# A change to a kernel

A Trainium2 kernel in Tile. Each change is traced through the code before it is run; then its result is given, and at the end why.

## The inputs

From the reference program:

~~~python
D_MODEL = 1024
BATCH = 1
SEQ = 1024
DEPTH = 2
HEAD_DIM = 64
N_HEADS = D_MODEL // HEAD_DIM
N_KV_HEADS = 4
GROUP = N_HEADS // N_KV_HEADS
HQ = N_HEADS * HEAD_DIM
HKV = N_KV_HEADS * HEAD_DIM
N_A_LAYERS = DEPTH // 2
N_B_LAYERS = DEPTH - N_A_LAYERS
SWA_WINDOW = 128
Q_BLOCK = 128
N_BRANCH = 3
CMP_LEN = 32
CMP_STRIDE = 16
CMP_HIDDEN = 256
SEL_BLOCK = 64
SEL_TOP = 8
SEL_FORCE_LOCAL = 2
SEL_CHUNK = 32
NSA_WINDOW = 512
NUM_BUCKETS = 32
MAX_DISTANCE = 128
EPS = 1e-6
NEG = -1e30
FORCE_BONUS = 1e6
A_IN = 2 * HQ + 2 * HKV
B_IN = HQ + N_BRANCH * N_HEADS + N_BRANCH * HQ
kernel_name = "yoco_swa_sink_nsa_hybrid"
_drawn_inputs = setup_inputs
def setup_inputs(seed: int = 0) -> dict:
    key = jax.random.key(seed)
    ks = jax.random.split(key, 24)
    f32 = jnp.float32
    nrm = lambda k, shape, s: jax.random.normal(k, shape, f32) * s
    return {
        "x": nrm(ks[0], (BATCH, SEQ, D_MODEL), 1.0),
        "rel_table": nrm(ks[1], (NUM_BUCKETS, N_HEADS), 0.5),
        "a_norm": 1.0 + nrm(ks[2], (N_A_LAYERS, D_MODEL), 0.02),
        "a_w_in": nrm(ks[3], (N_A_LAYERS, D_MODEL, A_IN), D_MODEL ** -0.5),
        "a_q_gain": 1.0 + nrm(ks[4], (N_A_LAYERS, HEAD_DIM), 0.02),
        "a_k_gain": 1.0 + nrm(ks[5], (N_A_LAYERS, HEAD_DIM), 0.02),
        "a_sink": nrm(ks[6], (N_A_LAYERS, N_HEADS), 1.0),
        "a_w_out": nrm(ks[7], (N_A_LAYERS, HQ, D_MODEL), HQ ** -0.5),
        "kv_norm": 1.0 + nrm(ks[8], (D_MODEL,), 0.02),
        "kv_w": nrm(ks[9], (D_MODEL, 2 * N_BRANCH * HKV), D_MODEL ** -0.5),
        "kv_k_gain": 1.0 + nrm(ks[10], (N_BRANCH, HEAD_DIM), 0.02),
        "cmp_k_pos": nrm(ks[11], (CMP_LEN, HEAD_DIM), 0.1),
        "cmp_k_w1": nrm(ks[12], (CMP_LEN * HEAD_DIM, CMP_HIDDEN), (CMP_LEN * HEAD_DIM) ** -0.5),
        "cmp_k_w2": nrm(ks[13], (CMP_HIDDEN, HEAD_DIM), CMP_HIDDEN ** -0.5),
        "cmp_v_pos": nrm(ks[14], (CMP_LEN, HEAD_DIM), 0.1),
        "cmp_v_w1": nrm(ks[15], (CMP_LEN * HEAD_DIM, CMP_HIDDEN), (CMP_LEN * HEAD_DIM) ** -0.5),
        "cmp_v_w2": nrm(ks[16], (CMP_HIDDEN, HEAD_DIM), CMP_HIDDEN ** -0.5),
        "b_norm": 1.0 + nrm(ks[17], (N_B_LAYERS, D_MODEL), 0.02),
        "b_w_in": nrm(ks[18], (N_B_LAYERS, D_MODEL, B_IN), D_MODEL ** -0.5),
        "b_q_gain": 1.0 + nrm(ks[19], (N_B_LAYERS, HEAD_DIM), 0.02),
        "b_w_out": nrm(ks[20], (N_B_LAYERS, HQ, D_MODEL), HQ ** -0.5),
    }
def setup_inputs(seed=0):
    import zlib
    import numpy as np
    out = dict(_drawn_inputs(seed))
    spreads = {}
    factors = {'a_norm': 8.0,
     'a_q_gain': 8.0,
     'a_k_gain': 8.0,
     'a_sink': 7.599,
     'kv_norm': 8.0,
     'kv_k_gain': 8.0,
     'cmp_k_pos': 8.0,
     'cmp_v_pos': 13.44,
     'b_norm': 8.0,
     'b_q_gain': 8.0}
    for name, (base, spread) in spreads.items():
        noise = np.random.default_rng([zlib.crc32(name.encode()), seed]).standard_normal(out[name].shape)
        drawn = base * np.exp(spread * noise) if base else spread * noise
        out[name] = __import__('jax').numpy.asarray(drawn.astype(out[name].dtype))
    for name, factor in factors.items():
        out[name] = (out[name] * factor).astype(out[name].dtype)
    return out
~~~

## The kernel

This version passes the check below. Parts that the changes do not touch are left out, as marked.

~~~python
import math
from contextlib import ExitStack
import numpy as np
import concourse.bass as bass
import concourse.tile as tile
from concourse import mybir
from concourse._compat import with_exitstack
F32 = mybir.dt.float32
F32R = mybir.dt.float32r
I32 = mybir.dt.int32
AF = mybir.ActivationFunctionType
ALU = mybir.AluOpType
# ... lines 13 to 15 left out
P = 128
S = 1024
D = 1024
NT = S // P
KC = D // P
NH = 16
NKV = 4
GRP = NH // NKV
HD = 64
# ... lines 25 to 27 left out
VW = 512
VOFF = 144
HW = 273
QW = 1072
CW = 268
ENC = 2048
def _bcast(ap, n, axis):
    shape = list(ap.shape)
    return ap.unsqueeze(axis).to_broadcast(shape[:axis] + [n] + shape[axis:])
def weave(lists):
    order = sorted(((k + 0.5) / len(x), z, k) for z, x in enumerate(lists) for k in range(len(x)))
    for _, z, k in order:
        lists[z][k]()
def pipeline(units):
    depth = len(units[0])
    for t in range(len(units) + depth - 1):
        weave([units[t - s][s] for s in range(depth - 1, -1, -1) if 0 <= t - s < len(units)])
class Trunk:
# ... lines 46 to 49 left out
        self.turn = 0
        self.small = ctx.enter_context(tc.tile_pool(name="small", bufs=1))
        self.st = ctx.enter_context(tc.tile_pool(name="st", bufs=3))
        self.ps = ctx.enter_context(tc.tile_pool(name="ps", bufs=4, space=PSUM))
        self.dram = ctx.enter_context(tc.tile_pool(name="dram", bufs=1, space=DRAM))
    def mm(self, name):
        return self.ps.tile([P, 512], F32, tag="mm", name=name)
    def tp(self, name):
        return self.ps.tile([P, 512], F32, tag="tp", name=name, bufs=2)
    def ob(self, name):
        return self.ps.tile([P, 512], F32, tag="ob", name=name, bufs=2)
    def copy(self, out, in_):
        self.flip ^= 1
        if self.flip:
            self.nc.scalar.copy(out, in_)
        else:
            self.nc.vector.tensor_copy(out, in_)
# ... lines 67 to 69 left out
        v.tensor_scalar(x, ss, scale, EPS, op0=ALU.mult, op1=ALU.add)
# ... lines 71 to 75 left out
        for _ in range(3):
# ... lines 77 to 80 left out
    def split(self, hi, lo, src, scale=None, lo_engine=None):
        nc = self.nc
        if scale is None:
            nc.scalar.copy(hi, src)
            (lo_engine or nc.vector).tensor_tensor(lo, src, hi.bitcast(F32), op=ALU.subtract)
        else:
            nc.scalar.activation(hi, src, AF.Copy, scale=scale)
            nc.vector.scalar_tensor_tensor(
                lo, src, scale, hi.bitcast(F32), op0=ALU.mult, op1=ALU.subtract
            )
    def load_w(self, w, c0, n, name, kt=8, r0=0):
        out = []
        for q in range(kt // 4):
            stg = self.wp.tile([P, 4, CW], F32, tag="stage", name=f"sg_{name}_{q}", bufs=2)
            self.nc.sync.dma_start(
                stg[:, :, :n],
# ... lines 97 to 103 stand in the diff
        h, o = divmod(i, 4)
        mm = self.nc.tensor.matmul
        for k in range(KC):
            xh, xl = (xt[h][:, z, k, o * P : (o + 1) * P] for z in (0, 1))
            wh, wl = (w[k // 4][:, z, k % 4, :n] for z in (0, 1))
            mm(ps[:, :n], xh, wh, start=(k == 0), stop=False)
            mm(ps[:, :n], xh, wl, start=False, stop=False)
            mm(ps[:, :n], xl, wh, start=False, stop=(k == KC - 1))
    def proj_feat(self, ps, xt, h, w, c):
        mm = self.nc.tensor.matmul
        for k in range(KC):
            xh, xl = (xt[h][:, z, k, :] for z in (0, 1))
            wh, wl = (w[k // 4][:, z, k % 4, c : c + P] for z in (0, 1))
            mm(ps, wh, xh, start=(k == 0), stop=False)
            mm(ps, wl, xh, start=False, stop=False)
# ... lines 119 to 146 stand in the diff
        self.valid0 = c[:, 2 * P + 64 : 2 * P + 65]
# ... lines 148 to 186 stand in the diff
        src = bass.AP(
            tensor=self.vecd.tensor, offset=self.vecd.offset, ap=[[1, P], [VW, NH], [1, HW]]
        )
        self.nc.sync.dma_start(h, src)
        return h
    def headnorm(self, pool, raw, nh, name):
        sq = pool.tile([P, nh * HD], F32, tag="sq", name=f"sq_{name}", bufs=1)
        self.nc.gpsimd.tensor_tensor(sq[:, : nh * HD], raw, raw, op=ALU.mult)
        ss = self.st.tile([P, NH], F32, tag="hs", name=f"hs_{name}")
        self.nc.vector.tensor_reduce(
            ss[:, :nh], sq[:, : nh * HD].rearrange("p (h d) -> p h d", d=HD), axis=AX.X, op=ALU.add
        )
        return self.rsqrt(ss[:, :nh], nh, 1.0 / HD, name)
    def dup(self, pool, raw, rs, nh, name, db=2):
        kd = pool.tile([P, 4, 2, HD], F32, tag="dup", name=f"dup_{name}", bufs=db)
        src = _bcast(raw.rearrange("p (h d) -> p h d", d=HD), 2, 2)
# ... lines 203 to 218 stand in the diff
            dst[HD:], src[HD:], gain[HD:], dst[HD:].bitcast(F32), op0=ALU.mult, op1=ALU.subtract
        )
    def query_tile(self, pool, raw, rs, h, gain, name):
        nc = self.nc
        kd = self.dup(pool, raw[:, h * 256 : (h + 1) * 256], rs[:, 4 * h : 4 * h + 4], 4, name, 1)
# ... lines 224 to 232 left out
    def pv_steps(self, pool, get, v, h, blocks, name):
# ... lines 234 to 236 left out
        def transpose(j):
            _, p = get()
            t = self.tp(f"pt_{name}_{j}")
            for z, g in enumerate((0, 2, 1, 3)):
                nc.tensor.transpose(t[:, z * P : (z + 1) * P], p[:, g, j * P : (j + 1) * P], self.ident)
            pt = pool.tile([P, 512], F32, tag="pt", name=f"pts_{name}_{j}", bufs=4)
            self.evac(pt, t)
            pts[j] = pt
        def product(j):
            o, _ = get()
            pt = pts.pop(j)
            for z in (0, 1):
                nc.tensor.matmul(
                    o[z * HD : (z + 1) * HD, :256],
                    v[:, blocks[j], h * HD : (h + 1) * HD],
                    pt[:, z * 256 : (z + 1) * 256],
                    start=(j == 0),
                    stop=(j == n - 1),
                )
        def step(j):
            def run():
                if j < n:
                    transpose(j)
                if j:
                    product(j - 1)
# ... lines 262 to 268 stand in the diff
            self.nc.vector.tensor_copy(out, in_)
    def z_chunk(self, pool, xt, w, c, ud, name):
        nc = self.nc
        for h in range(2):
            ps = self.mm(f"z_{name}_{h}")
            self.proj_feat(ps, xt, h, w, c)
            t = pool.tile([P, 512], F32, tag="zt", name=f"zt_{name}_{h}", bufs=2)
            nc.scalar.activation(t, ps, AF.Tanh, scale=0.5)
            u = pool.tile([P, 512], F32, tag="zu", name=f"zu_{name}_{h}", bufs=2)
            nc.vector.scalar_tensor_tensor(u, t, 1.0, ps, op0=ALU.add, op1=ALU.mult)
# ... lines 279 to 301 stand in the diff
        )
    def layer_a(self, qg):
        nc, tc, a = self.nc, self.tc, self.a
        self.uza = self.dram.tile([NT, NKV, P, 2, P], F32, name="uza")
        kv = tc.tile_pool(name="akv", bufs=1)
        kvp = kv.__enter__()
        kst = kvp.tile([P, NKV, S], F32R, name="akst")
        v = kvp.tile([P, NT, NKV * HD], F32, name="av")
        rs = []
# ... lines 311 to 339 stand in the diff
                for i in range(NT):
                    ps = self.mm(f"aq_{c}_{i}")
                    self.proj_tok(ps, xt, i, w, 256)
                    self.copy(q[i][:, c * 256 : (c + 1) * 256], ps[:, :256])
            for i in range(NT):
# ... lines 345 to 352 left out
        gt = []
        with tc.tile_pool(name="a2", bufs=2, side="right") as p2:
            dd = p2.tile([P, NH, 2 * P], F32, name="dda", bufs=1)
            with tc.tile_pool(name="hk", bufs=1, side="right") as ph:
# ... lines 357 to 369 left out
    def attn_a(self, pool, i, h, q, rs, kst, v, dd, gt, qg):
# ... lines 371 to 373 left out
        b0 = max(0, i - 1)
# ... lines 375 to 380 left out
            def run():
                if j == 0:
                    c["p"] = pool.tile([P, GRP, 256], F32, tag="p", name=f"p_{nm}", bufs=3)
                    c["mx"] = self.st.tile([P, GRP], F32, tag="mx", name=f"mx_{nm}")
                p, mx = c["p"], c["mx"]
                s = self.mm(f"s_{nm}_{j}")
                for z in range(2):
                    g = 2 * j + z
                    out = s[:, z * 256 : z * 256 + n]
                    self.qk(out, c["q"], g, kst[:, h, b0 * P : b0 * P + n])
                    nc.vector.tensor_tensor_reduce(
                        p[:, g, :n], out, dd[:, 4 * h + g, 256 - n :], 1.0, NEG, ALU.add, ALU.max, mx[:, g : g + 1]
                    )
# ... lines 394 to 400 left out
            es = self.st.tile([P, GRP], F32, tag="es", name=f"es_{nm}")
# ... lines 402 to 407 left out
        def scale():
            p, es, sums = c["p"], c["es"], c["sums"]
            nc.vector.tensor_tensor(sums, sums, es, op=ALU.add)
            r = self.st.tile([P, GRP], F32, tag="r", name=f"r_{nm}")
            nc.vector.reciprocal(r, sums)
            nc.vector.tensor_scalar(r, r, 0.5, None, op0=ALU.mult)
            for g in range(GRP):
                self.weigh(p[:, g, :n], r[:, g : g + 1], n, g < 2)
        def get():
            if "o" not in c:
                c["o"] = self.ob(f"o_{nm}")
            return c["o"], c["p"]
        def close():
            if gt[i] is None:
                gt[i] = qg.tile([P, KC, P], F32, tag="qg", name=f"ag_{i}")
# ... lines 423 to 425 left out
        pv = self.pv_steps(pool, get, v, h, list(range(b0, i + 1)), nm)
        return [[prep], [scores(0), scores(1), soft, scale], pv + [close]]
    def weigh(self, p, r, n, pool):
        if pool:
            self.nc.gpsimd.tensor_tensor(p, p, r.to_broadcast([P, n]), op=ALU.mult)
        else:
            self.nc.vector.tensor_scalar(p, p, r, None, op0=ALU.mult)
    def mid(self, gt, xt, pm):
# ... lines 434 to 461 stand in the diff
        nc.sync.dma_start(pt, pos.rearrange("(m t) d -> m (t d)", t=2))
        t = self.tp(f"pos_{name}")
        nc.tensor.transpose(t[:, :16], pt, self.ident[:16, :16])
        self.split(e[:, 0, ENC : ENC + 16], e[:, 1, ENC : ENC + 16], t[:, :16])
        nc.vector.memset(e[:, :, ENC + 16 :].bitcast(F32), 0.0)
        ph = [self.mm(f"hid_{name}_{c}") for c in range(2)]
        mm = nc.tensor.matmul
        for q in range(4):
            w = self.load_w(w1, 0, 256, f"{name}w{q}", kt=4, r0=q * 512)[0]
            for c in range(2):
                for kk in range(4):
                    k = 4 * q + kk
                    eh, el = (e[:, z, k : k + 8 * 257 + 1 : 8] for z in (0, 1))
                    wh, wl = (w[:, z, kk, c * P : (c + 1) * P] for z in (0, 1))
# ... lines 476 to 479 left out
        for c in range(2):
# ... lines 481 to 484 left out
            th = pool.tile([P, 256], F32, tag="th", name=f"th_{name}_{c}", bufs=2)
            nc.scalar.activation(th, hb, AF.Tanh, scale=0.5)
            u = pool.tile([P, 256], F32, tag="cu", name=f"cu_{name}_{c}", bufs=2)
            nc.vector.scalar_tensor_tensor(u, th, 1.0, hb, op0=ALU.add, op1=ALU.mult)
            us.append(u)
# ... lines 490 to 500 stand in the diff
        for z in range(2):
            r = slice(z * HD, (z + 1) * HD)
            sv = t[r].rearrange("p (h c z) -> p z h c", h=NKV, z=2)[:, z]
            dst = [
                e[r, y, :ENC].rearrange("p (h c) -> p h c", h=NKV)[:, :, i * 64 : (i + 1) * 64] for y in (0, 1)
            ]
            self.split(dst[0], dst[1], sv)
    def shared_kv(self, xt, kp, p1):
        nc, tc, a = self.nc, self.tc, self.a
        kw = a["kv_w"]
        self.kc = kp.tile([P, NKV, HD], F32R, name="kc")
        self.vbd = kp.tile([P, NKV, P], F32, name="vbd")
        self.ks = kp.tile([P, NKV, S], F32R, name="ks")
# ... lines 514 to 528 stand in the diff
                for c in range(2):
                    nc.tensor.matmul(
# ... lines 531 to 537 stand in the diff
            t = self.tp("ckt")
            for m in range(2):
                nc.tensor.transpose(t[:, m * P : (m + 1) * P], kd[:, m].rearrange("p a d -> p (a d)"), self.ident)
            self.key_stack(self.kc, t[:, :256].rearrange("p (h c) -> p h c", h=NKV), self.kg[0])
            us, w2 = self.compress(p1, a["cmp_v_w1"], a["cmp_v_w2"], a["cmp_v_pos"], es[1], "cv")
# ... lines 543 to 550 left out
                        )
            nc.vector.memset(self.vbd, 0.0)
            for z in range(2):
                r = slice(z * HD, (z + 1) * HD)
# ... lines 555 to 584 stand in the diff
            nc.vector.tensor_copy(k, r)
            rs.append(k)
            gl = self.small.tile([P, 3, NH], F32, tag="gl", name=f"gl_{i}", bufs=NT)
            gf = gl.rearrange("p b h -> p (b h)")
            nc.scalar.activation(gf, q[i][:, D:], AF.Tanh, scale=0.5)
            nc.vector.tensor_scalar(gf, gf, 0.25, 0.25, op0=ALU.mult, op1=ALU.add)
            gates.append(gl)
        self.uzb = self.dram.tile([NT, NKV, P, 6, P], F32, name="uzb")
        for b in range(3):
            for c in range(4):
# ... lines 595 to 601 stand in the diff
        banks = [nb] if nb <= 4 else [nb // 2, nb - nb // 2]
        n = nb * P
        c = {"reg": 0}
        def scores(g):
            def run():
# ... lines 607 to 638 left out
        def soft():
            negm = self.st.tile([P, GRP], F32, tag="negm", name=f"negm_{nm}")
            nc.vector.tensor_reduce(negm, c["mx"][:, :, : c["reg"]], axis=AX.X, op=ALU.max, negate=True)
            c["sums"] = self.st.tile([P, GRP], F32, tag="sums", name=f"sums_{nm}")
            for g in range(GRP):
                self.softmax_rows(c["p"], n, negm, g, c["sums"])
        def scale():
            r = self.st.tile([P, GRP], F32, tag="r", name=f"r_{nm}")
# ... lines 647 to 653 stand in the diff
            return c["o"], c["p"]
        pv = self.pv_steps(pool, get, v, h, list(range(b0, i + 1)), nm)
        return [scores(g) for g in range(GRP)] + [soft], [scale], pv + [lambda: done(c["o"])]
    def attn_b(self, pool, i, h, q, rs, gates, gt, qg):
        nc = self.nc
        nm = f"b{i}_{h}"
        hs = slice(4 * h, 4 * h + 4)
# ... lines 661 to 666 left out
        def cmp_scores():
# ... lines 668 to 670 left out
            c["pc"] = pc = pool.tile([P, GRP, HD], F32, tag="pc", name=f"pc_{nm}", bufs=2)
# ... lines 672 to 678 left out
        def cmp_soft():
            pc = c["pc"]
            sums = self.st.tile([P, GRP], F32, tag="sums", name=f"sumc_{nm}")
            nc.vector.tensor_reduce(sums, pc, axis=AX.X, op=ALU.add)
            r = self.st.tile([P, GRP], F32, tag="r", name=f"rc_{nm}")
# ... lines 684 to 690 stand in the diff
            nc.vector.scalar_tensor_tensor(pf, pc, TINY, pc, op0=ALU.is_ge, op1=ALU.mult)
            ic = self.st.tile([P, 1 + HD], F32, tag="ic", name=f"ic_{nm}")
            nc.vector.memset(ic[:, :1], 0.0)
            nc.vector.tensor_reduce(ic[:, 1:], pf.rearrange("p g c -> p c g"), axis=AX.X, op=ALU.add)
            sc = self.st.tile([P, 16], F32, tag="sc", name=f"sc_{nm}")
# ... lines 696 to 706 left out
            m4 = sel[:, j0 : j0 + 4].unsqueeze(1).unsqueeze(3).to_broadcast([P, GRP, 4, HD])
            for g in range(GRP):
                nc.gpsimd.tensor_tensor(
                    ns[:, g].rearrange("p (b k) -> p b k", k=HD), near[:, g].rearrange("p (b k) -> p b k", k=HD),
# ... lines 711 to 717 stand in the diff
            for j in range(2):
                nc.tensor.transpose(
                    t[:, j * P : (j + 1) * P], c["pc"][:, 2 * j : 2 * j + 2, :].rearrange("p g c -> p (g c)"), self.ident
                )
            c["pt"] = pt = pool.tile([P, 512], F32, tag="pt", name=f"ptsc_{nm}", bufs=4)
            self.evac(pt[:, :256], t[:, :256])
        def cmp_v():
            oc = self.ob(f"oc_{nm}")
            nc.tensor.matmul(oc[:, :256], self.vbd[:, h, :], c["pt"][:, :256], start=True, stop=True)
            if gt[i] is None:
                gt[i] = qg.tile([P, KC, P], F32, tag="qg", name=f"bg_{i}")
            c["acc"] = gt[i][:, 2 * h : 2 * h + 2, :]
            nc.vector.tensor_tensor(c["acc"], pair(oc), c["uz"][:, 0:2, :], op=ALU.mult)
        def gated(b):
            def run(o):
                t1 = pool.tile([P, 2, P], F32, tag="t1", name=f"t{b}_{nm}", bufs=2)
                nc.vector.tensor_tensor(t1, pair(o), c["uz"][:, 2 * b : 2 * b + 2, :], op=ALU.mult)
                nc.gpsimd.tensor_tensor(c["acc"], c["acc"], t1, op=ALU.add)
            return run
        b0 = max(0, i - 4)
# ... lines 738 to 741 left out
        ws, wn, wv = self.branch(
# ... lines 743 to 745 left out
        ss, sn, sv = self.branch(
            pool, f"s{nm}", h, lambda: c["q"], self.ks, self.vs, 0, i, gates[:, 1, hs],
            lambda: near if c["sel"] is None else c["ns"], far_sel, "psl", 1024, gated(1),
        )
        first = [prep, cmp_scores, cmp_soft] + ([select] if i >= 4 else []) + [cmp_gate]
# ... lines 751 to 757 stand in the diff
        qpool = tc.tile_pool(name="qga", bufs=9)
        qg = qpool.__enter__()
        gt = self.layer_a(qg)
        xpool = tc.tile_pool(name="xt", bufs=1, side="right")
        xp = xpool.__enter__()
        xt = self.new_xt(xp, "kv")
        with tc.tile_pool(name="mid", bufs=2, side="right") as pm:
            self.mid(gt, xt, pm)
# ... lines 766 to 784 stand in the diff
        with tc.tile_pool(name="b2", bufs=2, side="right") as p2:
            self.dd = p2.tile([P, NH, 2 * P], F32, name="ddb", bufs=1)
            self.cb = p2.tile([P, NH, 120], F32, name="cb", bufs=1)
            self.winm = p2.tile([P, 2 * P], F32, name="winm", bufs=1)
            self.vs = p2.tile([P, NT, NKV * HD], F32, name="vs", bufs=1)
# ... lines 790 to 799 left out
            units = []
            for i in range(NT):
                gt.append(None)
                for h in range(NKV):
                    units.append(self.attn_b(p2, i, h, q[i], rs[i], gates[i], gt, qg))
            pipeline(units)
# ... lines 806 to 819 stand in the diff
def kernel_body(ctx: ExitStack, tc: tile.TileContext, **a):
    Trunk(ctx, tc, a).build()
def _constants():
    c = np.zeros((P, 2 * P + 65), np.float32)
# ... lines 824 to 863 left out
~~~

## The check

Each version is built for the chip and then run in the instruction-level simulator with its race detector on. The run must end, and the outputs must be finite and agree with the reference within bounds. A version can fail by a data race, a semaphore race, a deadlock, NaN or inf, wrong values, a read of memory that it has not written, or a refusal by the build. The simulator fills memory that was never written with NaN and refuses most reads of bytes that still belong to an earlier tile. Tile gives a tile its slot at its first write; tiles of one tag take their slots in the order in which the code first writes them, while other ready work may be reordered; a deadlock over slots is found when the kernel is built.

## Change 1, to the kernel above

~~~diff
--- before.py
+++ after.py
@@ -97,7 +97,7 @@
                 w[r0 + q * 512 : r0 + (q + 1) * 512, c0 : c0 + n].rearrange("(k p) n -> p k n", p=P),
             )
             sl = self.wp.tile([P, 2, 4, CW], F32R, tag="w", name=f"w_{name}_{q}", bufs=self.wbufs)
-            self.split(sl[:, 0, :, :n], sl[:, 1, :, :n], stg[:, :, :n], lo_engine=self.nc.gpsimd)
+            self.split(sl[:, 0, :, :n], sl[:, 1, :, :n], stg[:, :, :n])
             out.append(sl)
         return out
     def proj_tok(self, ps, xt, i, w, n):
@@ -119,28 +119,32 @@
             mm(ps, wh, xl, start=False, stop=(k == KC - 1))
     def norm_t(self, pool, x, rstd, g, xt, i, name):
         nc = self.nc
-        xn = pool.tile([P, D], F32, tag="xn", name=f"xn_{name}_{i}", bufs=2)
-        nc.vector.scalar_tensor_tensor(xn, x, rstd, g, op0=ALU.mult, op1=ALU.mult)
         h, o = divmod(i, 4)
-        for k in range(0, KC, 4):
-            t = self.tp(f"xt_{name}_{i}_{k}")
-            for j in range(4):
-                nc.tensor.transpose(t[:, j * P : (j + 1) * P], xn[:, (k + j) * P : (k + j + 1) * P], self.ident)
-            src = t.rearrange("p (j c) -> p j c", j=4)
-            self.split(
-                xt[h][:, 0, k : k + 4, o * P : (o + 1) * P],
-                xt[h][:, 1, k : k + 4, o * P : (o + 1) * P],
-                src,
-            )
+        def scale():
+            nc.vector.scalar_tensor_tensor(x, x, rstd, g, op0=ALU.mult, op1=ALU.mult)
+        def turn(k):
+            def run():
+                t = self.tp(f"xt_{name}_{i}_{k}")
+                for j in range(4):
+                    nc.tensor.transpose(t[:, j * P : (j + 1) * P], x[:, (k + j) * P : (k + j + 1) * P], self.ident)
+                src = t.rearrange("p (j c) -> p j c", j=4)
+                self.split(
+                    xt[h][:, 0, k : k + 4, o * P : (o + 1) * P],
+                    xt[h][:, 1, k : k + 4, o * P : (o + 1) * P],
+                    src,
+                )
+            return run
+        return [scale, turn(0), turn(4)]
     def new_xt(self, pool, name):
         return [pool.tile([P, 2, KC, 512], F32R, tag="xt", name=f"xt_{name}_{h}", bufs=2) for h in range(2)]
     def sumsq(self, pool, x, ss, name):
-        junk = pool.tile([P, D], F32, tag="xn", name=f"jk_{name}", bufs=2)
-        self.nc.scalar.activation(junk, x, AF.Square, accum_out=ss)
+        junk = pool.tile([P, D], F32, tag="jk", name=f"jk_{name}", bufs=1)
+        self.nc.scalar.activation(junk[:, : x.shape[-1]], x, AF.Square, accum_out=ss)
     def constants(self):
         nc, a, sm = self.nc, self.a, self.small
+        dma = nc.gpsimd.dma_start
         c = sm.tile([P, 2 * P + 64 + 1], F32, name="consts")
-        nc.sync.dma_start(c, a["consts"])
+        dma(c, a["consts"])
         self.ident = c[:, :P]
         self.tri = c[:, P : 2 * P]
         self.force = c[:, 2 * P : 2 * P + 64].rearrange("p (t j) -> p t j", t=4)
@@ -148,39 +152,37 @@
         def halves(src, name, mul=None):
             t = sm.tile([P, 1], F32, name=name)
             for z in (0, 1):
-                nc.sync.dma_start(t[z * HD : (z + 1) * HD, :], src.rearrange("(d o) -> d o", o=1))
+                dma(t[z * HD : (z + 1) * HD, :], src.rearrange("(d o) -> d o", o=1))
             if mul is not None:
                 nc.vector.tensor_scalar(t, t, mul, None, op0=ALU.mult)
             return t
+        self.ak = halves(a["a_k_gain"][0], "ak")
         self.aq = halves(a["a_q_gain"][0], "aq", 0.125)
-        self.ak = halves(a["a_k_gain"][0], "ak")
         self.bq = halves(a["b_q_gain"][0], "bq", 0.125)
         self.kg = [halves(a["kv_k_gain"][b], f"kg{b}") for b in range(3)]
-        tmp = self.tc.tile_pool(name="ctmp", bufs=1, side="right")
-        sm = tmp.__enter__()
-        tb = sm.tile([32, NH], F32, name="tb")
-        nc.sync.dma_start(tb, a["rel_table"])
-        oh = sm.tile([32, VW], F32, name="oh")
-        nc.sync.dma_start(oh, a["onehot"])
+    def bias_vectors(self, tmp):
+        nc, a = self.nc, self.a
+        dma = nc.gpsimd.dma_start
+        tb = tmp.tile([32, NH], F32, name="tb", bufs=1)
+        dma(tb, a["rel_table"])
+        oh = tmp.tile([32, VW], F32, name="oh", bufs=1)
+        dma(oh, a["onehot"])
+        sk = tmp.tile([P, 2, NH], F32, name="sk", bufs=1)
+        dma(sk[:, 0, :], a["a_sink"][0].partition_broadcast(P))
+        dma(sk[:, 1, :], a["rel_table"][31].partition_broadcast(P))
         pv = self.mm("pvec")
         nc.tensor.matmul(pv[:NH, :], tb, oh, start=True, stop=True)
-        vec = sm.tile([NH, VW], F32, name="vec")
-        self.nc.vector.tensor_copy(vec, pv[:NH, :])
-        nc.vector.tensor_scalar(
-            vec[:, VOFF:], vec[:, VOFF:], vec[:, VW - 1 : VW], None, op0=ALU.subtract
-        )
+        vec = tmp.tile([NH, VW], F32, name="vec", bufs=1)
+        nc.vector.tensor_copy(vec, pv[:NH, :])
+        nc.vector.tensor_scalar(vec[:, VOFF:], vec[:, VOFF:], vec[:, VW - 1 : VW], None, op0=ALU.subtract)
         nc.vector.memset(vec[:, :VOFF], NEG)
         self.vecd = self.dram.tile([NH, VW], F32, name="vecd")
-        nc.sync.dma_start(self.vecd, vec)
-        sk = sm.tile([P, 2, NH], F32, name="sk")
-        nc.sync.dma_start(sk[:, 0, :], a["a_sink"][0].partition_broadcast(P))
-        nc.sync.dma_start(sk[:, 1, :], a["rel_table"][31].partition_broadcast(P))
+        dma(self.vecd, vec)
         self.sink = self.small.tile([P, NH], F32, name="sink")
         nc.vector.tensor_tensor(self.sink, sk[:, 0, :], sk[:, 1, :], op=ALU.subtract)
-        tmp.__exit__(None, None, None)
     def gain(self, pool, src, name):
         g = pool.tile([P, D], F32, tag="gain", name=name, bufs=1)
-        self.nc.sync.dma_start(g, src.partition_broadcast(P))
+        self.nc.gpsimd.dma_start(g, src.partition_broadcast(P))
         return g
     def hankel(self, pool, tag="hank", bufs=1):
         h = pool.tile([P, NH, HW], F32, tag=tag, name="hank", bufs=bufs)
@@ -203,16 +205,20 @@
         sc = rs.unsqueeze(2).unsqueeze(3).to_broadcast([P, nh, 2, HD])
         self.nc.gpsimd.tensor_tensor(kd[:, :nh], src, sc, op=ALU.mult)
         return kd
-    def key_tile(self, pool, ps, kst, gain, i, name):
-        nc = self.nc
-        raw = pool.tile([P, NKV * HD], F32, tag="kraw", name=f"kr_{name}_{i}", bufs=2)
-        nc.scalar.copy(raw, ps[:, : NKV * HD])
-        rs = self.headnorm(pool, raw, NKV, f"{name}_{i}")
-        kd = self.dup(pool, raw, rs, NKV, f"{name}_{i}")
-        t = self.tp(f"kt_{name}_{i}")
-        for h in range(NKV):
-            nc.tensor.transpose(t[:, h * P : (h + 1) * P], kd[:, h].rearrange("p a d -> p (a d)"), self.ident)
-        self.key_stack(kst[:, :, i * P : (i + 1) * P], t.rearrange("p (h c) -> p h c", h=NKV), gain)
+    def key_tile(self, pool, get, kst, gain, i, name):
+        nc = self.nc
+        c = {}
+        def norm():
+            c["raw"] = raw = pool.tile([P, NKV * HD], F32, tag="kraw", name=f"kr_{name}_{i}", bufs=3)
+            nc.scalar.copy(raw, get())
+            rs = self.headnorm(pool, raw, NKV, f"{name}_{i}")
+            c["kd"] = self.dup(pool, raw, rs, NKV, f"{name}_{i}")
+        def turn():
+            t = self.tp(f"kt_{name}_{i}")
+            for h in range(NKV):
+                nc.tensor.transpose(t[:, h * P : (h + 1) * P], c["kd"][:, h].rearrange("p a d -> p (a d)"), self.ident)
+            self.key_stack(kst[:, :, i * P : (i + 1) * P], t.rearrange("p (h c) -> p h c", h=NKV), gain)
+        return norm, turn
     def key_stack(self, dst, src, gain):
         self.nc.scalar.activation(dst, src, AF.Copy, scale=gain)
         self.nc.vector.scalar_tensor_tensor(
@@ -262,7 +268,7 @@
             return run
         return [step(j) for j in range(n + 1)]
     def evac(self, out, in_):
-        self.turn = (self.turn + 1) % 4
+        self.turn = (self.turn + 1) % 8
         if self.turn:
             self.nc.scalar.copy(out, in_)
         else:
@@ -279,23 +285,40 @@
             nc.sync.dma_start(
                 ud[4 * h : 4 * h + 4].rearrange("t p c -> p t c"), u.rearrange("p (t c) -> p t c", t=4)
             )
-    def out_proj(self, pool, w, name, gt, done, gb=2):
+    def out_proj(self, pool, w, name, gt, done):
+        units = []
+        mm = self.nc.tensor.matmul
+        ws = {}
+        def unit(half, i):
+            c = {}
+            def load():
+                if i == 0:
+                    ws[half] = [self.load_w(w, half * 512 + z * 256, 256, f"{name}_{half}_{z}") for z in range(2)]
+            def split(q):
+                def run():
+                    g = pool.tile([P, 2, 4, P], F32R, tag="gs", name=f"gs_{name}_{half}_{i}_{q}", bufs=3)
+                    self.split(g[:, 0], g[:, 1], gt[i][:, 4 * q : 4 * q + 4])
+                    c[q] = g
+                return run
+            def product(q):
+                def run():
+                    if q == 0:
+                        c["ps"] = [self.mm(f"op_{name}_{half}_{i}_{z}") for z in range(2)]
+                    for z in range(2):
+                        ps = c["ps"][z][:, :256]
+                        for k in range(4):
+                            wh, wl = (ws[half][z][q][:, y, k, :256] for y in (0, 1))
+                            gh, gl = (c[q][:, y, k] for y in (0, 1))
+                            mm(ps, gh, wh, start=(q == 0 and k == 0), stop=False)
+                            mm(ps, gh, wl, start=False, stop=False)
+                            mm(ps, gl, wh, start=False, stop=(q == 1 and k == 3))
+                return run
+            stages = done(i, half)
+            return [[load, split(0), split(1)], [product(0), product(1), lambda: stages[0](c["ps"])]] + stages[1:]
         for half in range(2):
-            ws = [self.load_w(w, half * 512 + c * 256, 256, f"{name}_{half}_{c}") for c in range(2)]
             for i in range(NT):
-                gs = pool.tile([P, 2, KC, P], F32R, tag="gs", name=f"gs_{name}_{half}_{i}", bufs=gb)
-                self.split(gs[:, 0], gs[:, 1], gt[i], lo_engine=self.nc.gpsimd)
-                pss = []
-                for c in range(2):
-                    ps = self.mm(f"op_{name}_{half}_{i}_{c}")
-                    mm = self.nc.tensor.matmul
-                    for k in range(KC):
-                        wh, wl = (ws[c][k // 4][:, z, k % 4, :256] for z in (0, 1))
-                        mm(ps[:, :256], gs[:, 0, k], wh, start=(k == 0), stop=False)
-                        mm(ps[:, :256], gs[:, 0, k], wl, start=False, stop=False)
-                        mm(ps[:, :256], gs[:, 1, k], wh, start=False, stop=(k == KC - 1))
-                    pss.append(ps)
-                done(i, half, pss)
+                units.append(unit(half, i))
+        return units
     def softmax_rows(self, p, n, negm, g, sums):
         self.nc.scalar.activation(
             p[:, g, :n], p[:, g, :n], AF.Exp, bias=negm[:, g : g + 1], accum_out=sums[:, g : g + 1]
@@ -311,29 +334,47 @@
         with ExitStack() as es:
             px = es.enter_context(tc.tile_pool(name="a1x", bufs=2, side="right"))
             xt = self.new_xt(px, "a")
+            w_in = a["a_w_in"][0]
             pn = tc.tile_pool(name="a1n", bufs=2, side="right")
             p1 = pn.__enter__()
+            x = []
+            for i in range(NT):
+                t = qg.tile([P, D], F32, tag="qg", name=f"x_{i}")
+                if i < 2:
+                    nc.sync.dma_start(t, a["x"][0, i * P : (i + 1) * P, :])
+                x.append(t)
             g = self.gain(p1, a["a_norm"][0], "ga")
-            w_in = a["a_w_in"][0]
+            self.constants()
+            wk = self.load_w(w_in, 1024, 256, "ak")
+            wv = self.load_w(w_in, 1280, 256, "av")
+            for i in range(2, NT):
+                nc.sync.dma_start(x[i], a["x"][0, i * P : (i + 1) * P, :])
+            self.bias_vectors(p1)
             ss = self.small.tile([P, NT], F32, name="ssa")
-            for i in range(NT):
-                x = p1.tile([P, D], F32, tag="x", name=f"x_{i}", bufs=2)
-                nc.sync.dma_start(x, a["x"][0, i * P : (i + 1) * P, :])
-                self.sumsq(p1, x, ss[:, i : i + 1], f"a{i}")
-                r = self.rsqrt(ss[:, i : i + 1], 1, 1.0 / D, f"a{i}")
-                self.norm_t(p1, x, r, g, xt, i, "a")
+            rstd = {}
+            def unit(i):
+                c = {}
+                def stat():
+                    self.sumsq(p1, x[i], ss[:, i : i + 1], f"a{i}")
+                    rstd[i] = self.rsqrt(ss[:, i : i + 1], 1, 1.0 / D, f"a{i}")
+                def norm(j):
+                    def run():
+                        if j == 0:
+                            c["n"] = self.norm_t(p1, x[i], rstd[i], g, xt, i, "a")
+                        c["n"][j]()
+                    return run
+                def keys():
+                    c["k"] = self.mm(f"ak_{i}")
+                    self.proj_tok(c["k"], xt, i, wk, 256)
+                def values():
+                    ps = self.mm(f"av_{i}")
+                    self.proj_tok(ps, xt, i, wv, 256)
+                    self.copy(v[:, i, :], ps[:, :256])
+                kn, kt = self.key_tile(p1, lambda: c["k"][:, :256], kst, self.ak, i, "a")
+                return [[stat, norm(0)], [norm(1), norm(2)], [keys, kn, values], [kt]]
+            pipeline([unit(i) for i in range(NT)])
             pn.__exit__(None, None, None)
             p1 = es.enter_context(tc.tile_pool(name="a1", bufs=2, side="right", reuse_waits="tile"))
-            w = self.load_w(w_in, 1024, 256, "ak")
-            for i in range(NT):
-                ps = self.mm(f"ak_{i}")
-                self.proj_tok(ps, xt, i, w, 256)
-                self.key_tile(p1, ps, kst, self.ak, i, "a")
-            w = self.load_w(w_in, 1280, 256, "av")
-            for i in range(NT):
-                ps = self.mm(f"av_{i}")
-                self.proj_tok(ps, xt, i, w, 256)
-                self.copy(v[:, i, :], ps[:, :256])
             q = [qg.tile([P, QW], F32, tag="qg", name=f"aq_{i}") for i in range(NT)]
             for c in range(4):
                 w = self.load_w(w_in, c * 256, 256, f"aq{c}")
@@ -434,28 +475,45 @@
         nc, a = self.nc, self.a
         self.x1d = self.dram.tile([NT, P, D], F32, name="x1d")
         g = self.gain(pm, a["kv_norm"], "gkv")
-        ss = self.small.tile([P, NT], F32, name="ssb")
+        ss = self.small.tile([P, NT, 2], F32, name="ssb")
         self.r1 = self.small.tile([P, NT], F32, name="r1")
-        left = []
-        def done(i, half, pss):
-            if half:
-                x1 = pm.tile([P, D], F32, tag="x1", name=f"x1_{i}", bufs=2)
-                nc.gpsimd.tensor_copy(x1[:, :512], left[i])
-            else:
-                x1 = pm.tile([P, 512], F32, tag="x1h", name=f"x1h_{i}", bufs=NT)
-                left.append(x1)
-            dst = x1[:, 512:] if half else x1
-            nc.sync.dma_start(dst, a["x"][0, i * P : (i + 1) * P, half * 512 : half * 512 + 512])
-            for c in range(2):
-                s = slice(c * 256, (c + 1) * 256)
-                nc.vector.tensor_tensor(dst[:, s], pss[c][:, :256], dst[:, s], op=ALU.add)
-            if half:
-                nc.sync.dma_start(self.x1d[i], x1)
-                self.sumsq(pm, x1, ss[:, i : i + 1], f"b{i}")
-                r = self.rsqrt(ss[:, i : i + 1], 1, 1.0 / D, f"b{i}")
-                nc.vector.tensor_copy(self.r1[:, i : i + 1], r)
-                self.norm_t(pm, x1, r, g, xt, i, "kv")
-        self.out_proj(pm, a["a_w_out"][0], "ao", gt, done, gb=1)
+        left = {}
+        def done(i, half):
+            c = {}
+            def add(pss):
+                x1 = pm.tile([P, 512], F32, tag=f"x1{half}", name=f"x1_{half}_{i}", bufs=3 if half else NT)
+                nc.sync.dma_start(x1, a["x"][0, i * P : (i + 1) * P, half * 512 : half * 512 + 512])
+                for z in range(2):
+                    s = slice(z * 256, (z + 1) * 256)
+                    nc.vector.tensor_tensor(x1[:, s], pss[z][:, :256], x1[:, s], op=ALU.add)
+                nc.sync.dma_start(self.x1d[i][:, half * 512 : half * 512 + 512], x1)
+                self.sumsq(pm, x1, ss[:, i, half : half + 1], f"b{i}_{half}")
+                c["x"] = x1
+                if not half:
+                    left[i] = x1
+            def stat():
+                if half:
+                    s1 = self.st.tile([P, 1], F32, tag="s1", name=f"s1_{i}")
+                    nc.vector.tensor_tensor(s1, ss[:, i, 0:1], ss[:, i, 1:2], op=ALU.add)
+                    r = self.rsqrt(s1, 1, 1.0 / D, f"b{i}")
+                    nc.vector.tensor_copy(self.r1[:, i : i + 1], r)
+                    for y, x1 in enumerate((left[i], c["x"])):
+                        nc.vector.scalar_tensor_tensor(
+                            x1, x1, self.r1[:, i : i + 1], g[:, y * 512 : (y + 1) * 512], op0=ALU.mult, op1=ALU.mult
+                        )
+            def turn(y):
+                def run():
+                    if half:
+                        x1 = (left[i], c["x"])[y]
+                        h, o = divmod(i, 4)
+                        t = self.tp(f"xt_kv_{i}_{y}")
+                        for j in range(4):
+                            nc.tensor.transpose(t[:, j * P : (j + 1) * P], x1[:, j * P : (j + 1) * P], self.ident)
+                        dst = [xt[h][:, z, 4 * y : 4 * y + 4, o * P : (o + 1) * P] for z in (0, 1)]
+                        self.split(dst[0], dst[1], t.rearrange("p (j c) -> p j c", j=4))
+                return run
+            return [add, [stat], [turn(0), turn(1)]]
+        pipeline(self.out_proj(pm, a["a_w_out"][0], "ao", gt, done))
     def compress(self, pool, w1, w2, pos, e, name):
         nc = self.nc
         pt = pool.tile([16, P], F32, tag="pos", name=f"pos_{name}", bufs=1)
@@ -490,11 +548,12 @@
         w2t = pool.tile([P, 2, HD], F32, tag="w2", name=f"w2_{name}", bufs=2)
         nc.sync.dma_start(w2t, w2.rearrange("(c p) d -> p c d", p=P))
         return us, w2t
-    def cmp_tokens(self, pool, ps, e, i, name):
-        nc = self.nc
-        kd = pool.tile([P, 4, 2, HD], F32, tag="dup", name=f"cd_{name}_{i}", bufs=2)
-        src = _bcast(ps[:, :256].rearrange("p (h d) -> p h d", d=HD), 2, 2)
-        nc.vector.tensor_copy(kd, src)
+    def cmp_dup(self, pool, ps, i, z):
+        kd = pool.tile([P, 4, 2, HD], F32, tag="dup", name=f"cd_{z}_{i}", bufs=2)
+        self.nc.vector.tensor_copy(kd, _bcast(ps[:, :256].rearrange("p (h d) -> p h d", d=HD), 2, 2))
+        return kd
+    def cmp_tokens(self, kd, e, i, name):
+        nc = self.nc
         t = self.tp(f"ct_{name}_{i}")
         for h in range(NKV):
             nc.tensor.transpose(t[:, h * P : (h + 1) * P], kd[:, h].rearrange("p a d -> p (a d)"), self.ident)
@@ -514,15 +573,19 @@
         self.kw = kp.tile([P, NKV, S], F32R, name="kwin")
         self.vd = [self.dram.tile([P, NT, NKV * HD], F32, name=f"vd{b}") for b in range(2)]
         with tc.tile_pool(name="enc", bufs=1) as pe:
-            es = []
-            for z, name in enumerate(("ck", "cv")):
-                e = pe.tile([P, 2, ENC + 32], F32R, name=f"e_{name}")
-                w = self.load_w(kw, z * 256, 256, name)
-                for i in range(NT):
-                    ps = self.mm(f"{name}_{i}")
-                    self.proj_tok(ps, xt, i, w, 256)
-                    self.cmp_tokens(p1, ps, e, i, name)
-                es.append(e)
+            es = [pe.tile([P, 2, ENC + 32], F32R, name=f"e_{n}") for n in ("ck", "cv")]
+            ws = [self.load_w(kw, z * 256, 256, n) for z, n in enumerate(("ck", "cv"))]
+            def unit(i):
+                def proj(z):
+                    def run():
+                        ps = self.mm(f"c{z}_{i}")
+                        self.proj_tok(ps, xt, i, ws[z], 256)
+                        c[z] = self.cmp_dup(p1, ps, i, z)
+                    return run
+                c = {}
+                return [[proj(0), proj(1)], [lambda: self.cmp_tokens(c[0], es[0], i, 0), lambda: self.cmp_tokens(c[1], es[1], i, 1)]]
+            pipeline([unit(i) for i in range(NT)])
+            self.kv_chunk(kw, xt, p1, 0)
             us, w2 = self.compress(p1, a["cmp_k_w1"], a["cmp_k_w2"], a["cmp_k_pos"], es[0], "ck")
             ps = self.mm("ck2")
             for m in range(2):
@@ -531,7 +594,7 @@
                         ps[:, m * HD : (m + 1) * HD], us[c][:, m * P : (m + 1) * P], w2[:, c, :],
                         start=(c == 0), stop=(c == 1),
                     )
-            raw = p1.tile([P, NKV * HD], F32, tag="kraw", name="kr_ck", bufs=2)
+            raw = p1.tile([P, NKV * HD], F32, tag="kraw", name="kr_ck", bufs=3)
             nc.scalar.activation(raw[:, :P], ps[:, :P], AF.Copy, scale=0.5)
             rs = self.headnorm(p1, raw[:, :P], 2, "ck")
             kd = self.dup(p1, raw[:, :P], rs, 2, "ck")
@@ -555,30 +618,43 @@
                 nc.scalar.activation(
                     self.vbd[r, :, r], ps[r, :256].rearrange("p (h d) -> p h d", h=NKV), AF.Copy, scale=0.5
                 )
-        for b, kst in enumerate((self.ks, self.kw)):
-            w = self.load_w(kw, 512 + b * 512, 256, f"bk{b}")
-            for i in range(NT):
-                ps = self.mm(f"bk{b}_{i}")
-                self.proj_tok(ps, xt, i, w, 256)
-                self.key_tile(p1, ps, kst, self.kg[1 + b], i, f"b{b}")
-            w = self.load_w(kw, 768 + b * 512, 256, f"bv{b}")
-            for i in range(NT):
+    def kv_chunk(self, kw, xt, p1, b, also=()):
+        nc = self.nc
+        kst = (self.ks, self.kw)[b]
+        wk = self.load_w(kw, 512 + b * 512, 256, f"bk{b}")
+        wv = self.load_w(kw, 768 + b * 512, 256, f"bv{b}")
+        def unit(i):
+            c = {}
+            def keys():
+                c["k"] = self.mm(f"bk{b}_{i}")
+                self.proj_tok(c["k"], xt, i, wk, 256)
+            def values():
                 ps = self.mm(f"bv{b}_{i}")
-                self.proj_tok(ps, xt, i, w, 256)
+                self.proj_tok(ps, xt, i, wv, 256)
                 vt = p1.tile([P, 256], F32, tag="vt", name=f"vt{b}_{i}", bufs=2)
                 self.copy(vt, ps[:, :256])
                 nc.sync.dma_start(self.vd[b][:, i, :], vt)
-    def proj_b(self, xt, qg, p1):
-        nc, a = self.nc, self.a
+            kn, kt = self.key_tile(p1, lambda: c["k"][:, :256], kst, self.kg[1 + b], i, f"b{b}")
+            return [[keys, kn, values], [kt] + (list(also[i - 4]) if also and i >= 4 else [])]
+        pipeline([unit(i) for i in range(NT)])
+    def queries_b(self, xt, qg, also):
+        a = self.a
         w_in = a["b_w_in"][0]
         q = [qg.tile([P, QW], F32, tag="qg", name=f"bq_{i}") for i in range(NT)]
-        rs, gates = [], []
         for c in range(4):
             w = self.load_w(w_in, c * CW, CW, f"bq{c}")
             for i in range(NT):
                 ps = self.mm(f"bq_{c}_{i}")
                 self.proj_tok(ps, xt, i, w, CW)
                 self.copy(q[i][:, c * CW : (c + 1) * CW], ps[:, :CW])
+                if c == 0 and i < 4:
+                    for step in also[i]:
+                        step()
+        return q
+    def gates_b(self, xt, q, p1):
+        nc, a = self.nc, self.a
+        w_in = a["b_w_in"][0]
+        rs, gates = [], []
         for i in range(NT):
             r = self.headnorm(p1, q[i][:, :D], NH, f"bq{i}")
             k = self.small.tile([P, NH], F32, tag="qrs", name=f"bqrs_{i}", bufs=NT)
@@ -595,7 +671,7 @@
                 w = self.load_w(w_in, QW + b * D + c * 256, 256, f"bz{b}{c}")
                 for z in range(2):
                     self.z_chunk(p1, xt, w, z * P, self.uzb[:, c, :, 2 * b + z, :], f"b{b}{c}{z}")
-        return q, rs, gates
+        return rs, gates
     def branch(self, pool, nm, h, q, kst, v, b0, i, gate, near, far, tag, width, done):
         nc = self.nc
         nb = i - b0 + 1
@@ -647,7 +723,7 @@
             nc.vector.reciprocal(r, c["sums"])
             nc.vector.tensor_tensor(r, r, gate, op=ALU.mult)
             for g in range(GRP):
-                self.weigh(c["p"][:, g, :n], r[:, g : g + 1], n, g < 2)
+                self.weigh(c["p"][:, g, :n], r[:, g : g + 1], n, g < 3)
         def get():
             if "o" not in c:
                 c["o"] = self.ob(f"o_{nm}")
@@ -684,7 +760,7 @@
             nc.vector.reciprocal(r, sums)
             if i == 0:
                 nc.vector.tensor_scalar(r, r, self.valid0, None, op0=ALU.mult)
-            nc.vector.tensor_tensor(pc, pc, _bcast(r, HD, 2), op=ALU.mult)
+            nc.gpsimd.tensor_tensor(pc, pc, _bcast(r, HD, 2), op=ALU.mult)
         def select():
             pc = c["pc"]
             pf = pool.tile([P, GRP, HD], F32, tag="pf", name=f"pf_{nm}", bufs=1)
@@ -711,7 +787,7 @@
                     m4[:, g], op=ALU.add,
                 )
         def cmp_gate():
-            nc.vector.tensor_tensor(c["pc"], c["pc"], _bcast(gates[:, 0, hs], HD, 2), op=ALU.mult)
+            nc.gpsimd.tensor_tensor(c["pc"], c["pc"], _bcast(gates[:, 0, hs], HD, 2), op=ALU.mult)
         pair = lambda o: o[:, :256].rearrange("p (j c) -> p j c", j=2)
         def cmp_t():
             t = self.tp(f"ptc_{nm}")
@@ -751,7 +827,6 @@
         return [first, ws + ss[:1] + wn + ss[1:] + sn, [cmp_t, cmp_v] + wv + sv]
     def build(self):
         nc, tc, a = self.nc, self.tc, self.a
-        self.constants()
         wpool = tc.tile_pool(name="w", bufs=1, side="right")
         self.wp = wpool.__enter__()
         self.wbufs = 5
@@ -766,19 +841,31 @@
         qpool.__exit__(None, None, None)
         kpool = tc.tile_pool(name="bk", bufs=1)
         kp = kpool.__enter__()
+        with tc.tile_pool(name="b0", bufs=2, side="right", reuse_waits="tile") as p1:
+            self.shared_kv(xt, kp, p1)
+        bn = tc.tile_pool(name="bn", bufs=2, side="right", reuse_waits="tile")
+        pn = bn.__enter__()
+        g = self.gain(pn, a["b_norm"][0], "gb")
+        xtb = []
+        def norm_b(i):
+            c = {}
+            def start():
+                if not xtb:
+                    xtb.extend(self.new_xt(xp, "b"))
+                x = pn.tile([P, D], F32, tag="x", name=f"xb_{i}", bufs=2)
+                nc.sync.dma_start(x, self.x1d[i])
+                c["n"] = self.norm_t(pn, x, self.r1[:, i : i + 1], g, xtb, i, "b")
+                c["n"][0]()
+            return [start, lambda: c["n"][1](), lambda: c["n"][2]()]
+        also = [norm_b(i) for i in range(NT)]
         with tc.tile_pool(name="b1", bufs=2, side="right", reuse_waits="tile") as p1:
-            self.shared_kv(xt, kp, p1)
-        with tc.tile_pool(name="bn", bufs=2, side="right", reuse_waits="tile") as p1:
-            g = self.gain(p1, a["b_norm"][0], "gb")
-            xt = self.new_xt(xp, "b")
-            for i in range(NT):
-                x = p1.tile([P, D], F32, tag="x", name=f"xb_{i}", bufs=1)
-                nc.sync.dma_start(x, self.x1d[i])
-                self.norm_t(p1, x, self.r1[:, i : i + 1], g, xt, i, "b")
+            self.kv_chunk(a["kv_w"], xt, p1, 1, also[:4])
         qpool = tc.tile_pool(name="qgb", bufs=9, reuse_waits="tile")
         qg = qpool.__enter__()
+        q = self.queries_b(xtb, qg, also[4:])
+        bn.__exit__(None, None, None)
         with tc.tile_pool(name="bz", bufs=2, side="right", reuse_waits="tile") as p1:
-            q, rs, gates = self.proj_b(xt, qg, p1)
+            rs, gates = self.gates_b(xtb, q, p1)
         xpool.__exit__(None, None, None)
         wpool.__exit__(None, None, None)
         gt = []
@@ -806,14 +893,16 @@
         with tc.tile_pool(name="wb", bufs=1, side="right", reuse_waits="tile") as self.wp, tc.tile_pool(
             name="fin", bufs=2, side="right", reuse_waits="tile"
         ) as pf:
-            def done(i, half, pss):
-                xi = pf.tile([P, 512], F32, tag="xi", name=f"xi_{half}_{i}", bufs=4)
-                nc.sync.dma_start(xi, self.x1d[i][:, half * 512 : (half + 1) * 512])
-                for c in range(2):
-                    s = slice(c * 256, (c + 1) * 256)
-                    nc.vector.tensor_tensor(xi[:, s], pss[c][:, :256], xi[:, s], op=ALU.add)
-                nc.sync.dma_start(a["out"][0, i * P : (i + 1) * P, half * 512 : (half + 1) * 512], xi)
-            self.out_proj(pf, a["b_w_out"][0], "bo", gt, done)
+            def done(i, half):
+                def add(pss):
+                    xi = pf.tile([P, 512], F32, tag="xi", name=f"xi_{half}_{i}", bufs=4)
+                    nc.sync.dma_start(xi, self.x1d[i][:, half * 512 : (half + 1) * 512])
+                    for z in range(2):
+                        s = slice(z * 256, (z + 1) * 256)
+                        nc.vector.tensor_tensor(xi[:, s], pss[z][:, :256], xi[:, s], op=ALU.add)
+                    nc.sync.dma_start(a["out"][0, i * P : (i + 1) * P, half * 512 : (half + 1) * 512], xi)
+                return [add]
+            pipeline(self.out_proj(pf, a["b_w_out"][0], "bo", gt, done))
         qpool.__exit__(None, None, None)
         kpool.__exit__(None, None, None)
 @with_exitstack
~~~

### Trace

1. The hunks, in order.
- `load_w`: `lo` of the split moves from gpsimd to vector.
- `norm_t`: scales `x` in place and returns `[scale, turn(0), turn(4)]`. Tag `xn` goes and `sumsq` gets tag `jk`, one slot.
- `constants`, `gain`: DMAs move to gpsimd. The bias part becomes `bias_vectors(tmp)`.
- `key_tile`: returns `norm, turn`; `kraw` has 3 slots.
- `evac`: modulus 8.
- `out_proj`: returns pipeline units; `gs` is [P,2,4,P] with 3 slots.
- `layer_a`: x tiles use tag `qg`; four-stage pipeline.
- `mid`: `x10` (8 slots), `x11` (3), `ss` [P,NT,2], `s1`.
- `shared_kv`, `kv_chunk`: pipelined; `proj_b` becomes `queries_b` and `gates_b`; the B norm is woven into `kv_chunk` and `queries_b`.
- `branch`, `cmp_soft`, `cmp_gate`: multiplies go to gpsimd.
- `build`: pools `b0`, `bn`, `b1`; the final `done` returns `[add]`.

2. Engine legality. The gpsimd operands `pc`, `r`, `gates` and `p` come from `pool.tile`, `self.st` and `self.small`, all SBUF; no PSUM operand reaches gpsimd. The `load_w` vector split reads `stg` and `hi`, both SBUF from partition 0. The gpsimd DMAs neither cast nor transpose. These close.

3. Are constants written before use? `self.constants()` now runs in `layer_a` before the pipeline; the first reader of `self.ident` is `turn(0)` of unit 0. `self.ak` is set before `key_tile(... self.ak ...)` evaluates it. `bias_vectors(p1)` writes `vecd` and `sink` before `a2` opens and `hankel` reads. `vecd` is written on the gpsimd queue and read by sync, through an AP on `self.vecd.tensor`. The queues alone give no order; the write-to-read edge is one that Tile records for the tensor, and it does not depend on which queue wrote.

4. Tag `qg`, 9 slots: x_0..x_7, then aq_0..aq_7, then ag_i. First writes follow that order: x_0, x_1, x_2..x_7 by DMA, then aq_0 on the ninth slot. aq_1 needs x_0 released; its last reader is `norm(2)` of unit 0, earlier in the code. ag_0 takes the slot of x_7, and ag_1 needs aq_0, read by the units of i=0. No cycle.

5. `layer_a` pipeline. At t=0 only stat/norm(0) of unit 0. At t=3 the weave order is keys(1) at 1/6, norm(1)(2) and stat(3) at 1/4, kt(0) then kn(1) at 1/2, norm(2)(2) and norm(0)(3) at 3/4, values(1). keys(1) reads xt columns written at t=2. At t=10 only kt(7) remains. `dup` has 2 slots: kd(1) is written after kt(0), so at most two live. Could `rstd[3]` be lost when kn(1) calls `rsqrt` before norm(0)(3)? `st` has 3 slots, and only one other result intervenes. The body of `rsqrt` is partly left out; the return by tile from `st` is as used before. The closures on `p1` run before `p1` is rebound.

6. `out_proj` weights at the half boundary. Unit 7's products run at t=8, where unit 8's load occurs. Both have length 3, so the order is product(0)(7), load(8), product(1)(7). With 5 `w` slots, half 0 holds four. New tile 1 takes the free slot, new tile 2 the slot of ws[0][0][0], last read by product(0)(7). New tile 3 takes the slot of ws[0][1][0], also last read by product(0)(7); new tile 4 needs ws[0][0][1], whose last reader product(1)(7) stands later in the code. Is that a deadlock? product(1)(7) needs `gs` of unit 7, split at t=7, and its two mm banks, already held since product(0)(7). It needs nothing from the new load, so it is ready work on TensorE and may go ahead; the split of tile 4 waits and then proceeds. No cycle. The two stage buffers only wait on those splits.

7. `gs`, 3 slots: at split(0)(u), product(0) and product(1) of u-1 are already written (tie goes to the later stage), so the slots free in order. The two `ps` tiles are separate mm banks, so each `start=` clears only its own; `stop` falls at q=1, k=3.

8. `mid`. `x11`: at step t the order is turn(0), stat, turn(1), add, at 0.25, 0.5, 0.75, 0.83. add(u-1) finds u-3 finished and u-2 live, so 3 slots suffice. `left[i]` is scaled in place after its DMA to `x1d`; that is a write after a read of a tile, tracked. Half 0 leaves `ss[:, i, 0:1]`, half 1 `ss[:, i, 1:2]`; `s1` adds them and `rsqrt` applies 1/D. `turn(y)` covers k = 4y..4y+3 from 512 columns: right shape. Unit depths are all 4; in the final projection all 2, since `stages[1:]` is empty.

9. `shared_kv`: order tok0(u-1), proj0(u), tok1(u-1), proj1(u). `dup` with 2 slots: d0(u) reuses d0(u-1) after tok0(u-1). Closes. `kv_chunk(...,0)` holds four `w` tiles after the previous four have had all reads.

10. The `xt` reuse, two slots. `start` of norm_b(0) calls `new_xt(xp, "b")` at t=5 while xt_kv_1 is still to be read for tiles 6 and 7. The slot is given at first write. xt_b_0 is written at t=5..8; xt_kv_0's last reader is keys/values of i=3, at t=3. xt_b_1 is first written in `queries_b` through `also[4:]`, after the whole of `kv_chunk`. There, c=0, i=0..3 read xtb[0], complete by then; i=3 runs also[7], and i=4 first reads xtb[1]. Ordered throughout. `x` in `bn` has 2 slots, each used within one unit.

11. Space, in bytes per partition. Layer A: qg 38592, akv 24576, w and stage 51456, xt 65536, `a1n` 4096+4096+64+2048+128+2048+1024+3072+4096 = 20672; sum 200832, against 200640 before. `mid` shrinks: 43008 against 45056.
`queries_b`: bk 35840, qgb 38592, 51456, 65536, `bn` 4096+8192 = 12288; sum 203712. The earlier `bz` peak is sq 4096, zt 4096, zu 4096, also 12288, so an equal peak already fitted.
`b0` with `enc` 33280: 35840+33280+51456+65536 = 186112, plus visible tags sq 1024, kraw 3072, dup 4096, vt 2048, pos 512, th 2048, cu 2048, w2 1024 = 15872, giving 201984. One or two tags there may be left out; growth is 1024 from `kraw`. Against 212992 (the Trainium skill's SBUF page gives about 208 KiB usable), about 11000 remain for `small`, `st` and left-out tags. Visible `small` is roughly 4 KiB. No overflow follows from these lines, though the total cannot be finished.

12. `gates_b` defines `rs, gates` and receives `q`; `queries_b` returns `q`, and `build` uses all three. PSUM stays at 4+2+2 = 8 banks.

13. Weighing. No step leads to a failure. The riskiest new access is the write of xt_b_0 during `kv_chunk(1)`, closed by `also[i - 4]` with `i >= 4` against half 0 ending at i=3. What remains is the space in `b0`, not fully visible, and the slot wait of step 6. The forecast is that the version passes.

Verdict before the run: it passes the check (chance of passing: 87 in 100).

### Result

The version passed the check.

## Why change 1 passed

A near version was refused by the build:

~~~text
ValueError: Not enough space for pool "a1n" with 36.1875 kb per partition, max_allocated=0 in MemoryType.SB. There was 24.96875 kb per partition left
  Pool allocated at kernel.py:339
  line 944, in kernel: kernel_body(tc, **args)
~~~

From that version to this one (the hunks that bear on the fault; 3 others are left out):

~~~diff
--- before.py
+++ after.py
@@ -340,6 +340,6 @@
             x = []
             for i in range(NT):
-                t = p1.tile([P, D], F32, tag="x", name=f"x_{i}", bufs=4)
-                if i < 4:
+                t = qg.tile([P, D], F32, tag="qg", name=f"x_{i}")
+                if i < 2:
                     nc.sync.dma_start(t, a["x"][0, i * P : (i + 1) * P, :])
                 x.append(t)
@@ -348,4 +348,6 @@
             wk = self.load_w(w_in, 1024, 256, "ak")
             wv = self.load_w(w_in, 1280, 256, "av")
+            for i in range(2, NT):
+                nc.sync.dma_start(x[i], a["x"][0, i * P : (i + 1) * P, :])
             self.bias_vectors(p1)
             ss = self.small.tile([P, NT], F32, name="ssa")
@@ -354,6 +356,4 @@
                 c = {}
                 def stat():
-                    if i >= 4:
-                        nc.sync.dma_start(x[i], a["x"][0, i * P : (i + 1) * P, :])
                     self.sumsq(p1, x[i], ss[:, i : i + 1], f"a{i}")
                     rstd[i] = self.rsqrt(ss[:, i : i + 1], 1, 1.0 / D, f"a{i}")
@@ -838,4 +842,6 @@
         kpool = tc.tile_pool(name="bk", bufs=1)
         kp = kpool.__enter__()
+        with tc.tile_pool(name="b0", bufs=2, side="right", reuse_waits="tile") as p1:
+            self.shared_kv(xt, kp, p1)
         bn = tc.tile_pool(name="bn", bufs=2, side="right", reuse_waits="tile")
         pn = bn.__enter__()
@@ -854,11 +860,11 @@
         also = [norm_b(i) for i in range(NT)]
         with tc.tile_pool(name="b1", bufs=2, side="right", reuse_waits="tile") as p1:
-            self.shared_kv(xt, kp, p1)
             self.kv_chunk(a["kv_w"], xt, p1, 1, also[:4])
         qpool = tc.tile_pool(name="qgb", bufs=9, reuse_waits="tile")
         qg = qpool.__enter__()
+        q = self.queries_b(xtb, qg, also[4:])
+        bn.__exit__(None, None, None)
         with tc.tile_pool(name="bz", bufs=2, side="right", reuse_waits="tile") as p1:
-            q, rs, gates = self.proj_b(xtb, qg, p1, also[4:])
-        bn.__exit__(None, None, None)
+            rs, gates = self.gates_b(xtb, q, p1)
         xpool.__exit__(None, None, None)
         wpool.__exit__(None, None, None)
~~~

The likeliest break was space in layer A. The `qg` pool (9 × 1072 × 4 = 38592 bytes) is open before `a1n`. The line `t = qg.tile([P, D], F32, tag="qg", name=f"x_{i}")` puts the eight x tiles in eight of its nine slots, so they cost nothing more, and `a1n` holds 20672 bytes.

The near version wrote `p1.tile(..., tag="x", ..., bufs=4)`, which adds 4 × 4096 = 16384 bytes. 20672 + 16384 = 37056 bytes = 36.1875 kb, the message's figure exactly. It had 24.96875 kb = 25568 bytes left. With the same room, the passing `a1n` leaves 4896 bytes. The deciding rule, that all open pools must fit together, comes from the message.

The later hunks likely prevent two more refusals (not run). With `bn` (12288) open, `shared_kv`'s visible sum 201984 becomes 214272, and `bz` beside it brings 203712 to 216000. Both exceed about 208 KiB, the usable size on the Trainium skill's SBUF page. `b0` now closes before `bn` opens, and `bn.__exit__` stands before `bz`.

Reuse of the `qg` slots is ordered: x_0..x_7, aq_0..aq_7, ag_i, each after the earlier readers.

On a chip. No chip run of this version is shown, and a pass in the simulator leaves that open.

The trace in hindsight. Step 11 decided it: its 20672 bytes for `a1n` are confirmed to the byte by the message once the four x slots are added. Step 11 left its total unfinished; the message's 25568 bytes close it for `a1n`, with 4896 to spare. The pass settles the open doubt over left-out tags in `b0` and the slot wait of step 6 at the half boundary, as far as build and simulator go. Step 5 rested on the partly left-out `rsqrt`, step 11 on tags not printed, and step 3 on Tile tracking `vecd` through a hand-built `bass.AP`.

To carry over. When tiles move between pools or a pool's lifetime is stretched over another, add up every pool open at that moment; tiles that borrow, under the same tag, idle slots of a pool already open, and are no larger than those slots, cost no space.
